# A change to a kernel

A Trainium2 kernel in Tile for eight cores. Each change is traced through the code before it is run; then its result is given, and at the end why.

## The inputs

From the reference program:

~~~python
D_MODEL = 1024
BATCH = 1
SEQ = 512
DEPTH = 1
MLA_HEADS = 8
MLA_Q_LORA = 256
MLA_KV_LORA = 256
MLA_NOPE = 64
MLA_ROPE = 32
MLA_V = 64
ROPE_THETA = 10000.0
DIL_PAIRS = ((128, 1), (512, 4), (2048, 16))
DIL_GROUPS = 3
DIL_HEADS_PER_GROUP = 4
DIL_HEAD_DIM = 128
DIL_HEADS = DIL_GROUPS * DIL_HEADS_PER_GROUP
MEM_LEN = 256
MEM_HEADS = 4
MEM_HEAD_DIM = 128
D_FF = 2816
N_BRANCHES = 3
Q_BLOCK = 128
EPS = 1e-5
ALPHA = (2 * DEPTH) ** 0.25
BETA = (8 * DEPTH) ** -0.25
MLA_OUT = MLA_HEADS * MLA_V
DIL_OUT = DIL_HEADS_PER_GROUP * DIL_HEAD_DIM
DIL_QKV = 3 * DIL_HEADS * DIL_HEAD_DIM
MEM_OUT = MEM_HEADS * MEM_HEAD_DIM
GATE_COLS = N_BRANCHES * D_MODEL
IN_SPLITS = (MLA_Q_LORA, MLA_KV_LORA, MLA_ROPE, DIL_QKV, MEM_OUT, GATE_COLS)
IN_COLS = MLA_Q_LORA + MLA_KV_LORA + MLA_ROPE + DIL_QKV + MEM_OUT + GATE_COLS
kernel_name = "hybrid_gated_mla_dilated_mem_encoder"
_first_inputs = setup_float32
_narrow_inputs = setup_float32
~~~

The reference program's inputs, by name, type and shape, before any split over the cores:

~~~text
x: bfloat16 [1, 512, 1024]
mem: bfloat16 [1, 256, 1024]
w_in: bfloat16 [1, 1024, 8736]
mla_q_norm: bfloat16 [1, 256]
mla_kv_norm: bfloat16 [1, 256]
w_uq: bfloat16 [1, 256, 768]
w_ukv: bfloat16 [1, 256, 1024]
w_mem_kv: bfloat16 [1, 1024, 1024]
w_br_mla: bfloat16 [1, 512, 1024]
w_br_dil: bfloat16 [1, 512, 1024]
w_br_mem: bfloat16 [1, 512, 1024]
w_o: bfloat16 [1, 1024, 1024]
ffn1_w_gate: bfloat16 [1, 1024, 2816]
ffn1_w_up: bfloat16 [1, 1024, 2816]
ffn1_w_down: bfloat16 [1, 2816, 1024]
ffn2_w_gate: bfloat16 [1, 1024, 2816]
ffn2_w_up: bfloat16 [1, 1024, 2816]
ffn2_w_down: bfloat16 [1, 2816, 1024]
ln1_g: bfloat16 [1, 1024]
ln1_b: bfloat16 [1, 1024]
ln2_g: bfloat16 [1, 1024]
ln2_b: bfloat16 [1, 1024]
ln3_g: bfloat16 [1, 1024]
ln3_b: bfloat16 [1, 1024]
~~~

## The kernel

This version passes the check below. Parts that the changes do not touch are left out, as marked.

~~~python
import contextlib
import numpy as np
import ml_dtypes
import concourse.bass as bass
from concourse.replica_groups import get_hbm_peer
from concourse import mybir
BF = mybir.dt.bfloat16
F32, FR = mybir.dt.float32, mybir.dt.float32r
I32 = mybir.dt.int32
AF = mybir.ActivationFunctionType
OP = mybir.AluOpType
AX = mybir.AxisListType
GROUPS = [list(range(8))]
ALPHA = 2.0 ** 0.25
EPS = 1e-5
CORE = ("core_a", "core_b", "hbm")
def input_shard_spec():
    return {
        "ffn1_w_gate": (None, None, CORE),
        "ffn1_w_up": (None, None, CORE),
        "ffn1_w_down": (None, CORE, None),
        "ffn2_w_gate": (None, None, CORE),
        "ffn2_w_up": (None, None, CORE),
        "ffn2_w_down": (None, CORE, None),
        "w_uq": (None, None, CORE),
        "w_ukv": (None, None, CORE),
    }
def _rope():
    pos = np.arange(512, dtype=np.float32)
    inv = (1.0 / (10000.0 ** (np.arange(0, 32, 2, dtype=np.float32) / 32))).astype(np.float32)
    ang = pos[:, None] * inv[None, :]
    cos, sin = np.cos(ang).T, np.sin(ang).T
    return np.concatenate([cos, cos, -sin, sin], 0).astype(np.float32)
# ... lines 34 to 36 left out
    scale = np.float32(96.0 ** -0.5)
# ... lines 38 to 54 left out
    sl = (2.0 ** (-8.0 * np.arange(1, 13, dtype=np.float32) / 12)).reshape(3, 4)
# ... lines 56 to 60 left out
def kernel(tc, ins, outs):
    nc = tc.nc
    V, S, G, PE, SP = nc.vector, nc.scalar, nc.gpsimd, nc.tensor, nc.sync
# ... lines 64 to 71 left out
    SYNC = mybir.DependencyInfo(mybir.DependencyClass.Sync, mybir.DependencyReason.DATA)
    with contextlib.ExitStack() as es:
        W = es.enter_context(tc.sbuf_pool(name="wts", bufs=1))
        A = es.enter_context(tc.sbuf_pool(name="acts", bufs=1))
        T = es.enter_context(tc.sbuf_pool(name="tmp", bufs=2))
        P = es.enter_context(tc.psum_pool(name="ps", bufs=1))
        es.enter_context(tc.manual_schedule())
        def mmp(shape=(128, 512), dt=F32, name="mm"):
            return P.tile(list(shape), dt, name=name, tag="mm", bufs=4)
        def accp(shape=(128, 512), dt=F32, name="acc"):
            return P.tile(list(shape), dt, name=name, tag="acc", bufs=2)
        def tpp(shape=(128, 1024), dt=BF, name="tp"):
            return P.tile(list(shape), dt, name=name, tag="tp", bufs=1)
        def stp(shape=(128, 512), dt=F32, name="st"):
            return P.tile(list(shape), dt, name=name, tag="st", bufs=1)
        def mm(o, lhsT, rhs, start, stop, **k):
            return PE.matmul(o, lhsT=lhsT, rhs=rhs, start=start, stop=stop, **k)
        def evac(eng, o, i, scale=None):
            if eng == "V":
                if scale is None:
                    return V.tensor_copy(o, i)
                return V.tensor_scalar(out=o, in0=i, scalar1=scale, scalar2=None, op0=OP.mult)
            if scale is None:
                return S.copy(o, i)
            return S.activation(o, i, AF.Copy, scale=scale)
        wsrc = W.tile([128, 512], BF, name="wsrc")
        V.memset(wsrc[:], 1.0)
        epst = W.tile([128, 1], F32, name="epst")
        V.memset(epst[:], EPS)
        def preload(func):
            d = T.tile([128, 1], F32, name="preload")
            S.activation(d[:], epst[:], func)
        def warm(n, cols=512):
            ps = mmp(name="warm")
            for i in range(n):
                mm(ps[:, :cols], wsrc[:, 0:128], wsrc[:, :cols], True, True)
        hold = []
        def load(o, i, **k):
            d = SP.dma_start(out=o, in_=i, **k)
            while hold:
                tc.add_manual_dep(d.ins, hold.pop().ins.name, SYNC)
            return d
        kp = "(k p) f -> p k f"
        x_nat = W.tile([128, 4, 1024], BF, name="x_nat", tag="xw")
        xv = ins["x"][0].rearrange("(t p) d -> p t d", p=128)
        wg1 = W.tile([128, 8, 352], BF, name="wg1", tag="wg")
        wu1 = W.tile([128, 8, 352], BF, name="wu1", tag="wu")
        cst = W.tile([128, 3, 128], BF, name="cst")
# ... lines 120 to 136 left out
        def load_down(i):
            wd = W.tile([128, 3, 1024], BF, name=f"wd{i}", tag="wd")
            src = ins[f"ffn{i}_w_down"][0]
            load(wd[:, 0:2, :], src[0:256, :].rearrange("(m p) d -> p m d", p=128))
            load(wd[0:96, 2, :], src[256:352, :])
            return wd
        wd1 = load_down(1)
        eyer = W.tile([128, 128], FR, name="eyer")
        lnt = W.tile([128, 6, 8], BF, name="lnt")
        ln_nat = W.tile([48, 128], BF, name="ln_nat")
        win = ins["w_in"][0].rearrange("(k p) c -> p k c", k=8)
        wdA, wdB, wdC = ([W.tile([128, 2, 4, 128], BF, name=f"wd{s}{i}", tag=f"wd{s}{i}") for i in range(n)] for s, n in (("A", 6), ("B", 2), ("C", 4)))
# ... lines 149 to 152 left out
        def load_half(t, i, src):
            load(t[i][:, bass.ds(half, 1)].unsqueeze(3), src)
        def load_dil(t, i, *gs):
            for n, g in enumerate(gs):
                load_half(t, i + n, dilh[:, bass.ds(half, 1), :, g, bass.ds(head, 1), :])
        def wk(t, i, dt):
            return t[i][:, dt // 4, dt % 4, :]
        rs_in = [A.tile([128, 8, 8, 32], BF, name=f"rsin{h}") for h in range(2)]
        rs_out = [A.tile([128, 8, 8, 32], BF, name=f"rsout{h}") for h in range(2)]
        h1own = A.tile([128, 2, 8, 32], BF, name="h1own")
        h1all = A.tile([128, 2, 8, 8, 32], BF, name="h1all")
        CH = ((0, 32), (32, 64))
        h2own = [A.tile([128, 8, b - a], BF, name=f"h2own{a}") for a, b in CH]
        h2all = h1all
        h1flat = h1all[:].rearrange("p h r d j -> p (h r d j)")
        split = lambda t: [t[:].rearrange("p s d j -> p (s d j)")[:, 1024 * i:1024 * i + 1024].rearrange("p (s d j) -> p s d j", s=8, d=4) for i in range(2)]
        c_own = A.tile([128, 5, 64], BF, name="c_own")
        c_all = A.tile([128, 8, 5, 64], BF, name="c_all")
        g_in = [A.tile([128, 8, 3, 32], BF, name=f"g_in{c}") for c in range(2)]
        g_all = [A.tile([128, 8, 3, 32], BF, name=f"g_all{c}") for c in range(2)]
        x_in = [A.tile([128, 8, 3, 32], BF, name=f"x_in{c}") for c in range(2)]
        x_all = [A.tile([128, 8, 3, 32], BF, name=f"x_all{c}") for c in range(2)]
        for c in range(2):
            G.memset(x_in[c][:], 0.0)
        f_in = [A.tile([128, 256], BF, name=f"f_in{a}") for a, b in CH]
        f_all = [h1flat[:, 2048 * c:2048 * c + 2048].rearrange("p (r f) -> p r f", r=8) for c in range(2)]
        km_own = A.tile([128, 2, 128], BF, name="km_own")
        km_rem = A.tile([128, 2, 128], BF, name="km_rem")
        shared = [km_rem[:], *[t[:] for t in wdA + wdB + wdC]] + [t[:] for t in rs_out] + [h1all[:], c_all[:]] + [t[:] for t in g_all + x_all]
        cc = es.enter_context(tc.collective(replica_groups=GROUPS, shared_outs=shared, sems=29))
        sems = list(cc.sems)
        def xchg(o, i, acquire=None, **kw):
            sem = sems.pop(0)
            inc = cc.remote_dma_broadcast_einops(o, i, remote_sem=sem, **kw)
            cc.wait_inc(sem, inc, acquire=[o if acquire is None else acquire])
        def pair(pieces, acquire, sources):
            sem, sent = sems.pop(0), sems.pop(0)
            for arm in tc.SwitchCoreId([mybir.EngineType.Pool], n=128):
                peer = get_hbm_peer(arm.pa)
                inc = loc = 0
                for o, i in pieces(arm.logical % 2):
                    cc.remote_dma(o, i, remote_sem=sem, local_sem=sent, pid=peer.peer_pid, routing_id=peer.peer_routing_id, dma_engine_mask=peer.peer_dma_mask)
                    inc += bin(peer.peer_dma_mask).count("1")
            cc.wait_inc(sent, inc, acquire_for_writing=sources)
            cc.wait_inc(sem, inc, acquire=acquire)
        def share(ts):
            pair(lambda h: [(t[:, h], t[:, h]) for t in ts], [t[:] for t in ts], [t[:] for t in ts])
        load_dil(wdA, 0, 3, 6, 0, 1, 2)
        load_half(wdA, 5, mqh[:, bass.ds(half, 1), :, bass.ds(head, 1), :])
# ... lines 202 to 204 left out
        xT = W.tile([128, 8, 2, 8, 32], BF, name="xT", tag="xtw")
        def transpose_x(t, hs=(0, 1)):
            for h in hs:
                tp = P.tile([128, 4, 16, 8], BF, name="tpx", tag=("acc", "tp", "st", "acc")[2 * (t % 2) + h], bufs=(2, 1, 1, 2)[2 * (t % 2) + h])
                for d in range(4):
                    PE.transpose(tp[:, d], x_nat[:, t, 128 * (4 * h + d):128 * (4 * h + d) + 128], ident)
                evac("VS"[(h + t) % 2], xT[:, 4 * h:4 * h + 4, t // 2, :, 16 * (t % 2):16 * (t % 2) + 16].rearrange("p d r j -> p d j r"), tp[:])
        class Ffn:
            def __init__(f, n, rhs, wg, wu, wd, rin, rout):
                f.n, f.rhs, f.w, f.wd, f.rin, f.rout = n, rhs, (wg, wu), wd, rin, rout
                f.hT = T.tile([128, 3, 8 * n], BF, name="hT")
                f.vv = []
            def gates(f, parts=((0, 4, (0, 1, 2)), (4, 8, (0, 1, 2)))):
                f.ps = [mmp((128, 2, 8 * f.n)) for _ in range(3)]
                for d0, d1, ms in parts:
                    for m in ms:
                        k = 128 if m < 2 else 96
                        for dt in range(d0, d1):
                            mm(f.ps[m][:k, 0, :], f.w[0][:, dt, 128 * m:128 * m + k], f.rhs(dt), dt == 0, dt == 7)
                for m in range(3):
                    k = 128 if m < 2 else 96
                    th = T.tile([128, 8 * f.n], F32, name="th")
                    S.activation(th[:k], f.ps[m][:k, 0, :], AF.Tanh, scale=0.5)
                    vv = T.tile([128, 8 * f.n], F32, name="vv", bufs=3)
                    V.scalar_tensor_tensor(out=vv[:k], in0=th[:k], scalar=1.0, in1=f.ps[m][:k, 0, :], op0=OP.add, op1=OP.mult)
                    f.vv.append(vv)
            def up(f, m, act=True):
                k = 128 if m < 2 else 96
                ps = f.ps[m]
                for dt in range(8):
                    mm(ps[:k, 1, :], f.w[1][:, dt, 128 * m:128 * m + k], f.rhs(dt), dt == 0, dt == 7)
                if act:
                    f.act(m)
            def up_all(f):
                for d0 in (0, 4):
                    for m in range(3):
                        k = 128 if m < 2 else 96
                        for dt in range(d0, d0 + 4):
                            mm(f.ps[m][:k, 1, :], f.w[1][:, dt, 128 * m:128 * m + k], f.rhs(dt), dt == 0, dt == 7)
                for m in range(3):
                    f.act(m)
            def act(f, m):
                k = 128 if m < 2 else 96
                V.tensor_tensor(out=f.hT[:k, m, :], in0=f.vv[m][:k], in1=f.ps[m][:k, 1, :], op=OP.mult)
            def down(f, engs, mids={}):
                def part(ps, c, o, ms):
                    for m in ms:
                        k = 128 if m < 2 else 96
                        mm(ps[:, o, :, :], f.wd[:k, m, 128 * c:128 * c + 128], f.hT[:k, m, :], m == 0, m == 2)
                first = [mmp((128, 2, 8, f.n)) for _ in range(2)]
                for i in range(2):
                    part(first[i], 2 * i, 0, (0, 1))
# ... lines 257 to 259 left out
                for i, (e, d, n) in enumerate(zip(engs, (0, 2, 4, 6, 7), (2, 2, 2, 1, 1))):
                    ps = first[i] if i < 2 else mmp((128, n, 8, f.n))
                    for o in range(n):
                        part(ps, d + o, o, (2,) if i < 2 and o == 0 else (0, 1, 2))
                    h, d0 = d // per, d % per
                    last = evac(e, f.rin[h][:, :, d0:d0 + n, :], ps[:].rearrange("p d r j -> p r d j"), scale=0.25)
                    if d0 + n == per:
                        xchg(f.rout[h], f.rin[h], rearrange="R p S d j -> S p R d j")
                    if i in mids:
                        mids[i]()
                return last
        def rs_start(res, nd=8, pool=None):
            acc = (pool or accp)((128, nd, 32))
            mm(acc[:], eyer[:], res, True, False)
            return acc
        def rs_sum(acc, rout, start=False):
            for r in range(8):
                mm(acc[:], ident, rout[:, r], start and r == 0, r == 7)
        def rs_tree(rout, res):
            t4 = T.tile([128, 4, 8, 32], F32, name="t4", tag="sb", bufs=1)
            y = T.tile([128, 8, 32], F32, name="yt", bufs=1)
            def half(eng, d):
                for o, a, b in ((t4[:, :, d], rout[:, 0:4, d], rout[:, 4:8, d]), (t4[:, 0:2, d], t4[:, 0:2, d], t4[:, 2:4, d]), (t4[:, 0, d], t4[:, 0, d], t4[:, 1, d])):
                    eng.tensor_tensor(out=o, in0=a, in1=b, op=OP.add)
            def last():
                V.tensor_tensor(out=y[:], in0=res, in1=t4[:, 0], op=OP.add)
            return y, half, last
        class Ln:
            def __init__(f, idx, pieces=1):
                f.idx, f.n, f.np = idx, 32, 0
                f.t1 = T.tile([128, 8, 32], F32, name="ln_t1")
                f.ysq = T.tile([128, 8, 32], BF, name="ysq")
                f.ybf = T.tile([128, 8, 32], BF, name="ybf")
                f.nd = 8 // pieces
            def add(f, y, psum=True, eng=V):
                sl = slice(f.nd * f.np, f.nd * f.np + f.nd)
                f.np += 1
                f.y = y
                if psum:
                    V.tensor_copy(f.t1[:, sl], y)
                    f.y, y = f.t1[:], f.t1[:, sl]
                S.activation(f.ysq[:, sl], y, AF.Square)
                eng.tensor_copy(f.ybf[:, sl], y)
            def stats(f):
                f.st = stp((128, 2, f.n))
                for k, src in enumerate((f.ybf, f.ysq)):
                    for dt in range(8):
                        mm(f.st[:, k, :], ones_d, src[:, dt, :], dt == 0, dt == 7)
            def finish(f, outv):
                f.part1()
                f.part2()
                f.scale()
                return f.shift(outv)
            def part1(f, pool=False):
                n = f.n
                var = T.tile([128, n], F32, name="var")
                musq = T.tile([128, n], F32, name="musq")
                f.rstd = T.tile([128, n], F32, name="rstd")
                if not pool:
                    S.activation(musq[:], f.st[:, 0, :], AF.Square)
                    V.tensor_tensor(out=f.t1[:], in0=f.y, in1=f.bc(f.st[:, 0, :]), op=OP.subtract)
                    V.scalar_tensor_tensor(out=var[:], in0=f.st[:, 1, :], scalar=EPS, in1=musq[:], op0=OP.add, op1=OP.subtract)
                    S.activation(f.rstd[:], var[:], AF.Sqrt)
                    V.tensor_tensor(out=f.t1[:], in0=f.t1[:], in1=f.gb(0), op=OP.mult)
                    return
                mean = T.tile([128, n], F32, name="meansb")
                V.tensor_copy(mean[:], f.st[:, 0, :])
                V.tensor_tensor(out=musq[:], in0=mean[:], in1=mean[:], op=OP.mult)
                halves = ((V, slice(0, 4)), (G, slice(4, 8)))
                for eng, sl in halves:
                    eng.tensor_tensor(out=f.t1[:, sl], in0=f.y[:, sl], in1=f.bc(mean[:])[:, sl], op=OP.subtract)
                V.scalar_tensor_tensor(out=var[:], in0=f.st[:, 1, :], scalar=EPS, in1=musq[:], op0=OP.add, op1=OP.subtract)
                S.activation(f.rstd[:], var[:], AF.Sqrt)
                for eng, sl in halves:
                    eng.tensor_tensor(out=f.t1[:, sl], in0=f.t1[:, sl], in1=f.gb(0)[:, sl], op=OP.mult)
            def part2(f):
                V.reciprocal(f.rstd[:], f.rstd[:])
            def bc(f, a):
                return a.unsqueeze(1).to_broadcast([128, 8, f.n])
            def gb(f, k):
                return lnt[:, 2 * f.idx + k, :].unsqueeze(2).to_broadcast([128, 8, f.n])
            def scale(f, sl=slice(0, 8), eng=V):
                eng.tensor_tensor(out=f.t1[:, sl], in0=f.t1[:, sl], in1=f.bc(f.rstd[:])[:, sl], op=OP.mult)
            def shift(f, outv, sl=slice(0, 8), eng=V):
                return eng.tensor_tensor(out=outv, in0=f.t1[:, sl], in1=f.gb(1)[:, sl], op=OP.add)
            def copy32(f, out32):
                G.tensor_tensor(out=f.t1[:], in0=f.t1[:], in1=f.gb(1), op=OP.add)
                G.tensor_scalar(out=out32, in0=f.t1[:], scalar1=ALPHA, scalar2=None, op0=OP.mult)
        class LnTok:
            def __init__(f):
                f.ysq = T.tile([128, 8, 32], BF, name="ysq")
                f.ybf = T.tile([128, 8, 32], BF, name="ybf")
                f.tp = tpp((128, 2, 128))
                f.st = stp((128, 2, 32))
                f.stt = T.tile([128, 2, 32], F32, name="stt")
            def add(f, d0, ys):
                nd = ys[0].shape[1]
                n = len(ys)
                for i in range(n):
                    sl = slice(d0 + nd * i, d0 + nd * i + nd)
                    V.tensor_copy(f.ybf[:, sl], ys[i][:])
                    S.activation(f.ysq[:, sl], ys[i][:], AF.Square)
            def stats(f):
                for k, src in enumerate((f.ybf, f.ysq)):
                    for dt in range(8):
                        mm(f.st[:, k, :], ones_d, src[:, dt, :], dt == 0, dt == 7)
                for dt in range(8):
                    q, e = dt // 2, dt % 2
                    PE.transpose(f.tp[32 * q:32 * q + 32, e, :], f.ybf[:, dt, :], ident)
            def part1(f):
                nv = T.tile([128, 1], F32, name="nvar")
                f.rstd = T.tile([128, 1], F32, name="rstd1")
                f.t1 = T.tile([128, 256], F32, name="ln_t1")
                V.transpose(out=f.stt[:].rearrange("p k t -> p (k t)"), in_=f.st[:].rearrange("p k t -> p (k t)"))
                m = f.stt[:, 0, 0:1]
                V.scalar_tensor_tensor(out=nv[:], in0=m, scalar=m, in1=f.stt[:, 1, 0:1], op0=OP.mult, op1=OP.subtract)
                S.activation(f.rstd[:], nv[:], AF.Sqrt, bias=epst[:], scale=-1.0)
                V.scalar_tensor_tensor(out=f.t1[:], in0=f.tp[:].rearrange("p a b -> p (a b)"), scalar=m, in1=gbt[:, 0, :], op0=OP.subtract, op1=OP.mult)
                V.reciprocal(f.rstd[:], f.rstd[:])
            def store(f, c, q0, nq):
                ps = slice(32 * q0, 32 * (q0 + nq))
                i = V.scalar_tensor_tensor(out=f_in[c][ps], in0=f.t1[ps], scalar=f.rstd[ps, 0:1], in1=gbt[ps, 1, :], op0=OP.mult, op1=OP.add)
                f.send(c, q0, nq)
                return i
            def send(f, c, q0, nq):
                ps = slice(32 * q0, 32 * (q0 + nq))
                xchg(f_all[c][ps], f_in[c][ps], repeat="R t f -> S t R f")
            def out(f, c, q0, nq):
                load(ov[c, q0:q0 + nq], f_all[c][32 * q0:32 * (q0 + nq)])
        ov = out[0].rearrange("(h j r) (q d) -> h q j r d", h=2, r=8, q=4)
        gbt = W.tile([128, 2, 256], BF, name="gbt")
        h1f = A.tile([128, 8, 64], FR, name="h1f")
        h2f = [A.tile([128, 8, b - a], FR, name=f"h2f{a}") for a, b in CH]
        xoT = A.tile([128, 8, 64], FR, name="xoT")
        warm(5)
        for h in range(2):
            transpose_x(0, (h,))
            transpose_x(1, (h,))
        fA = Ffn(32, lambda dt: xT[:, dt, 0], wg1, wu1, wd1, [rs_in[0][:]], [rs_out[0][:]])
        fA.gates(((0, 4, (0, 1)), (4, 8, (0, 1)), (0, 8, (2,))))
        fA.up_all()
# ... lines 401 to 407 left out
        for h in range(2):
            V.tensor_scalar(out=xoT[:, :, 32 * h:32 * h + 32], in0=xT[:, :, h, bass.ds(pid_v, 1), :].rearrange("p d r j -> p d (r j)"), scalar1=ALPHA, scalar2=None, op0=OP.mult)
        fB = Ffn(32, lambda dt: xT[:, dt, 1], wg1, wu1, wd1, [rs_in[1][:]], [rs_out[1][:]])
        fB.gates()
        preload(AF.Sqrt)
        accA = accp((128, 8, 32))
        rs_sum(accA, rs_out[0][:], True)
        yA = T.tile([128, 8, 32], F32, name="yt", bufs=1)
        V.tensor_tensor(out=yA[:], in0=xoT[:, :, 0:32], in1=accA[:], op=OP.add)
        lnA = Ln(0)
        lnA.add(yA[:], psum=False)
        tp = tpp((128, 48))
        PE.transpose(tp[:], ln_nat[:], ident[0:48, 0:48])
# ... lines 421 to 426 left out
        lnA.part2()
        lnA.scale()
        fB.up(2)
        h1A = lnA.shift(h1own[:, 0])
        xchg(h1all[:, 0], h1own[:, 0], repeat="R p d j -> S p R d j")
        lnA.copy32(h1f[:, :, 0:32])
        rsB = fB.down("SVSVS")
        accB = rs_start(xoT[:, :, 32:64])
        cng = W.tile([128, 4], BF, name="cng")
        load(cng[:, 0:2], ins["mla_q_norm"][0].rearrange("(k p) -> p k", p=128), allow_slow_non_contiguous=True)
        load(cng[:, 2:4], ins["mla_kv_norm"][0].rearrange("(k p) -> p k", p=128), allow_slow_non_contiguous=True)
        kcs = W.tile([128, 64], F32, name="kcs")
        load(kcs[64:128, :], kown_d[bass.ds(pid, 1), :, :])
        lm = W.tile([128, 64], F32, name="lm")
        load(lm[64:128, :], lmat_d[64:128, :])
        mem_nat = A.tile([128, 1024], BF, name="mem_nat")
        load(mem_nat[:], ins["mem"][0][bass.ds(half * 128, 128), :])
        wc = W.tile([128, 8, 576], BF, name="wc", tag="cw")
# ... lines 445 to 448 left out
        tqs = W.tile([128, 512], F32, name="tqs")
        wgt = W.tile([128, 8, 384], BF, name="wgt")
# ... lines 451 to 455 left out
        h1sel = A.tile([128, 2, 8, 2, 2, 32], BF, name="h1sel", tag="hs")
        qT = A.tile([128, 4, 2, 2, 64], BF, name="qT")
        kT = A.tile([128, 2, 2, 2, 2, 32], BF, name="kT")
        kv0T = A.tile([128, 2, 2, 256], BF, name="kv0T")
        v0 = A.tile([128, 4, 128], BF, name="v0")
        v12 = A.tile([128, 2, 2, 128], BF, name="v12")
        def select(hf):
            hv = h1all[:, hf].rearrange("p (u s b) d j -> p u s b d j", u=2, s=2)
            for u in range(2):
                V.tensor_copy(h1sel[:, :, :, hf, u, :], hv[:, u, bass.ds(half_v, 1), :, :, :].rearrange("p s b d j -> p (s b) d j"))
        def proj_kv0(hf, eng):
            pk = mmp((128, 2, 256))
            for k in range(2):
                for dt in range(8):
                    mm(pk[:, k, :], wk(wdA, k, dt), h1all[:, hf, :, dt, :], dt == 0, dt == 7)
            evac(eng, kv0T[:, :, hf, :], pk[:])
        def proj_q(hf, pq, q):
            for dt in range(8):
                mm(pq[:, q, :], wk(wdA, 2 + q, dt), h1sel[:, :, dt, hf].rearrange("p b u j -> p b (u j)"), dt == 0, dt == 7)
        def evac_q(hf, pq, eng):
            evac(eng, qT[:, :, hf], pq[:].rearrange("p q (b f) -> p q b f", b=2), scale=128.0 ** -0.5)
        def proj_k(hf, eng):
            pk = mmp((128, 2, 128))
            for g in range(2):
                for dt in range(8):
                    mm(pk[:, g, :], wk(wdB, g, dt), h1sel[:, :, dt, hf].rearrange("p b u j -> p b (u j)"), dt == 0, dt == 7)
            evac(eng, kT[:, :, :, hf].rearrange("p q b u j -> p q b (u j)"), pk[:].rearrange("p q (b f) -> p q b f", b=2))
        def gate_mm(pg, hf, b, d0):
            for dt in range(d0, d0 + 4):
                mm(pg[:], wgt[:, dt, 128 * b:128 * b + 128], h1all[:, hf, :, dt, :], dt == 0, dt == 7)
        def gate_act(pg, hf, b):
            return lambda: S.activation(g_in[hf][:, :, b, :], pg[:], AF.Tanh, scale=0.5)
        def proj_gate(hf, b):
            pg = mmp((128, 8, 32))
            gate_mm(pg, hf, b, 0)
            gate_mm(pg, hf, b, 4)
            return gate_act(pg, hf, b)
        def send_g(hf):
            f = lambda t: t[:].rearrange("p s b j -> p s (b j)")
            xchg(f(g_all[hf]), f(g_in[hf]), rearrange="R p S f -> S p R f", acquire=g_all[hf][:])
        select(0)
        proj_kv0(0, "S")
        pq = mmp((128, 4, 128))
        proj_q(0, pq, 0)
        rs_sum(accB, rs_out[1][:])
        lnB = Ln(0)
        lnB.add(accB[:])
        proj_q(0, pq, 1)
        proj_q(0, pq, 2)
        lnB.stats()
        h1B = lnB.finish(h1own[:, 1])
        proj_q(0, pq, 3)
        evac_q(0, pq, "S")
        proj_k(0, "S")
        xchg(h1all[:, 1], h1own[:, 1], repeat="R p d j -> S p R d j")
        G.tensor_copy(wc[:, :, 544:560], wc[:, :, 528:544])
        G.tensor_copy(wc[:, :, 560:576], wc[:, :, 512:528])
# ... lines 513 to 515 left out
        memT = A.tile([128, 8, 128], BF, name="memT")
        for h in range(2):
            tp = P.tile([128, 4, 128], BF, name="tpm", tag="mm", bufs=4)
            for d in range(4):
                PE.transpose(tp[:, d, :], mem_nat[:, 128 * (4 * h + d):128 * (4 * h + d) + 128], ident)
            evac("SV"[h], memT[:, 4 * h:4 * h + 4, :], tp[:])
        pg1 = mmp((128, 8, 32))
        gate_mm(pg1, 0, 1, 0)
        pc = stp((128, 5, 64))
        for t in range(5):
            k = 128 if t < 4 else 64
            o = pc[:, t, :] if t < 4 else pc[64:128, t, :]
            for dt in range(8):
                mm(o, wc[:, dt, 128 * t:128 * t + k], h1own[:, :, dt, :], dt == 0, dt == 7)
        c32 = A.tile([128, 4, 64], F32, name="c32")
        csq = A.tile([128, 4, 64], BF, name="csq")
        S.activation(csq[:], pc[:, 0:4, :], AF.Square)
        kt = A.tile([128, 64], F32, name="kt")
        V.tensor_tensor(out=kt[64:128, :], in0=pc[64:128, 4, :], in1=kcs[64:128, :], op=OP.mult)
        V.tensor_tensor(out=c32[:], in0=pc[:, 0:4, :], in1=cng[:].unsqueeze(2).to_broadcast([128, 4, 64]), op=OP.mult)
        pg0 = mmp((128, 8, 32))
        gate_mm(pg0, 0, 0, 0)
        pst = mmp((128, 3, 64))
        for q in range(2):
            for t in range(2):
                mm(pst[:, q, :], ones_c, csq[:, 2 * q + t, :], t == 0, t == 1)
        mm(pst[64:128, 2, :], lm[64:128, :], kt[64:128, :], True, True)
        gate_mm(pg0, 0, 0, 4)
        ga = [gate_act(pg0, 0, 0)]
        crs = A.tile([128, 128], F32, name="crs")
        S.activation(crs[:].rearrange("p (q j) -> p q j", q=2), pst[:, 0:2, :], AF.Sqrt, bias=epst[:])
        S.copy(c_own[64:128, 4, :], pst[64:128, 2, :])
        xchg(c_all[64:128, :, 4, :], c_own[64:128, 4, :], repeat="R p j -> S p R j")
        V.reciprocal(crs[:], crs[:])
        for q in range(2):
            cd = V.tensor_tensor(out=c_own[:, 2 * q:2 * q + 2, :], in0=c32[:, 2 * q:2 * q + 2, :],
                                 in1=crs[:, 64 * q:64 * q + 64].unsqueeze(1).to_broadcast([128, 2, 64]), op=OP.mult)
        xchg(c_all[:, :, 0:4, :], c_own[:, 0:4, :], repeat="R p t j -> S p R t j")
        hold.append(h1B)
        wuq = W.tile([128, 2, 128], BF, name="wuq")
        load(wuq[:, :, 0:96], ins["w_uq"][0].rearrange("(k p) c -> p k c", p=128))
        wukv = W.tile([128, 2, 128], BF, name="wukv")
# ... lines 558 to 560 left out
        slp = W.tile([128, 4], F32, name="slp")
        load(slp[:], slopes_d[bass.ds(pid, 1), :, :])
        dists = W.tile([128, 1152], BF, name="dists")
        load(dists[:], dist_d[bass.ds(half, 1), :, :])
        wbd = [W.tile([128, 4, 1024], BF, name="wbdil", tag="xtw"), W.tile([128, 4, 1024], BF, name="wbmem", tag="cw")]
        load(wbd[0][:], ins["w_br_dil"][0].rearrange("(h p) c -> p h c", p=128))
        wbm = W.tile([128, 4, 1024], BF, name="wbm", tag="xw")
        wbmv = ins["w_br_mla"][0].rearrange("(h p) c -> p h c", p=128)
        gate_mm(pg1, 0, 1, 4)
        ga += [gate_act(pg1, 0, 1), proj_gate(0, 2)]
        preload(AF.Tanh)
        for g in ga:
            g()
        send_g(0)
        select(1)
        proj_kv0(1, "S")
        G.tensor_copy(wuq[:, :, 96:112], wuq[:, :, 80:96])
        G.tensor_copy(wuq[:, :, 112:128], wuq[:, :, 64:80])
        ps = mmp((128, 2, 128))
        for dt in range(8):
            mm(ps[:, 0, :], wk(wdC, 2, dt), memT[:, dt, :], dt == 0, dt == 7)
        for dt in range(8):
            mm(ps[:, 1, :], memT[:, dt, :], wk(wdC, 3, dt), dt == 0, dt == 7)
        km = evac("S", km_own[:], ps[:])
        pair(lambda h: [(km_rem[:], km_own[:])], [km_rem[:]], [km_own[:]])
        hold.append(km)
        load(wbd[1][:], ins["w_br_mem"][0].rearrange("(h p) c -> p h c", p=128))
        load(wbm[:, 0:2, :], wbmv[:, 0:2, :])
        wo = [None] * 4 + [W.tile([128, 1024], BF, name=f"wo{k}") for k in range(4, 8)]
        for k in range(4, 8):
            load(wo[k][:], ins["w_o"][0][128 * k:128 * k + 128, :])
        qx = A.tile([128, 512], FR, name="qx")
        kx = A.tile([128, 512], FR, name="kx")
        vx = A.tile([128, 4, 2, 64], BF, name="vx")
        ps = mmp()
        for k in range(2):
            mm(ps[:], wuq[:, k, :], c_all[:, :, k, :], k == 0, k == 1)
        rj = lambda t, c: t[:].rearrange("p (r c j) -> p r c j", r=8, c=2)[:, :, c]
        for c in range(2):
            V.tensor_tensor(out=qx[:, 256 * c:256 * c + 256].rearrange("p (r j) -> p r j", r=8), in0=rj(ps, c), in1=rj(tqs, c), op=OP.mult)
        ps = mmp()
        for k in range(2):
            mm(ps[0:64, :], wukv[:, k, 0:64], c_all[:, :, 2 + k, :], k == 0, k == 1)
        S.copy(kx[0:64, :], ps[0:64, :])
        V.tensor_copy(kx[64:128, :].rearrange("p (r j) -> p r j", r=8), c_all[64:128, :, 4, :])
        ps = mmp((128, 4, 64))
        for t in range(4):
            for e in range(2):
# ... lines 609 to 612 left out
        bias = A.tile([128, 1152], F32, name="bias")
        class Mla:
            def __init__(f, c, t):
                f.c, f.t = c, t
            def s1(f):
                f.ps = mmp()
                mm(f.ps[:], qx[:, 256 * f.c + 128 * f.t:256 * f.c + 128 * f.t + 128], kx[:], True, True)
            def s2(f):
                nm = T.tile([128, 1], F32, name="nm")
                V.tensor_reduce(out=nm[:], in_=f.ps[:], axis=AX.X, op=OP.max, negate=True)
                f.pr = T.tile([128, 512], BF, name="pr", bufs=3)
                f.den = T.tile([128, 1], F32, name="den", bufs=3)
                S.activation(f.pr[:], f.ps[:], AF.Exp, bias=nm[:], accum_out=f.den[:])
            def s4(f, eng="V"):
                rd = T.tile([128, 1], F32, name="rd")
                V.reciprocal(rd[:], f.den[:])
                if eng == "S":
                    S.activation(f.pr[:], f.pr[:], AF.Copy, scale=rd[:])
                else:
                    V.tensor_scalar(out=f.pr[:], in0=f.pr[:], scalar1=rd[:], scalar2=None, op0=OP.mult)
            def s5(f, eng="S"):
                tp = tpx((128, 4, 128))
                for k in range(4):
                    PE.transpose(tp[:, k, :], f.pr[:, 128 * k:128 * k + 128], ident)
                f.pT = T.tile([128, 4, 128], BF, name="pT")
                evac(eng, f.pT[:], tp[:])
            def s7(f):
                po = accp((128, 128))
                for k in range(4):
                    mm(po[:], vx[:, k].rearrange("p e c -> p (e c)"), f.pT[:, k, :], k == 0, k == 3)
                f.last = S.activation(x_in[f.c][:, 4 * f.t:4 * f.t + 4, 2, :], po[:].rearrange("p (r j) -> p r j", r=4), AF.Copy, scale=slp[:, 3:4])
        class Dil:
            def __init__(f, c):
                f.c = c
            def s1(f):
                c = f.c
                f.ps0, f.ps1 = mmp(), mmp()
                q = lambda g: qT[:, g, c].rearrange("p b f -> p (b f)")
                mm(f.ps0[:], q(0), kv0T[:, 0].rearrange("p h f -> p (h f)"), True, True)
                for g in range(2):
                    for b in range(2):
                        mm(f.ps1[64 * b:64 * b + 64, 128 * g:128 * g + 128], qT[:, 1 + g, c, b], kT[:, g, b].rearrange("p h u j -> p (h u j)"), True, True)
            def s1m(f):
                for i, t in enumerate((km_own, km_rem)):
                    mm(f.ps1[:, 256 + 128 * i:384 + 128 * i], qT[:, 3, f.c].rearrange("p b f -> p (b f)"), t[:, 0, :], True, True)
            def s2(f):
                c = f.c
                sb = T.tile([128, 768], F32, name="sb", bufs=1)
                mx = T.tile([128, 4], F32, name="mx")
                nx = T.tile([128, 1], F32, name="nx")
                V.tensor_tensor_reduce(out=sb[:, 0:512], in0=f.ps0[:], in1=bias[:, 256 * (1 - c):256 * (1 - c) + 512], scale=1.0, scalar=-3.0e38, op0=OP.add, op1=OP.max, accum_out=mx[:, 0:1])
                gk = lambda a: a.rearrange("p (g k) -> p g k", g=2)
                V.tensor_tensor_reduce(out=gk(sb[:, 512:768]), in0=gk(f.ps1[:, 0:256]), in1=gk(bias[:, 768:1152])[:, :, 64 * (1 - c):64 * (1 - c) + 128], scale=1.0, scalar=mx[:, 0:1], op0=OP.add, op1=OP.max, accum_out=mx[:, 1:2])
                V.tensor_scalar(out=nx[:], in0=mx[:, 1:2], scalar1=-1.0, scalar2=None, op0=OP.mult)
                f.pr = T.tile([128, 1024], BF, name="prd")
                f.den = T.tile([128, 2], F32, name="dend")
                S.activation(f.pr[:, 0:768], sb[:], AF.Exp, bias=nx[:], accum_out=f.den[:, 0:1])
            def s2m(f):
                nxm = T.tile([128, 1], F32, name="nxm")
                V.tensor_reduce(out=nxm[:], in_=f.ps1[:, 256:512], axis=AX.X, op=OP.max, negate=True)
                S.activation(f.pr[:, 768:1024], f.ps1[:, 256:512], AF.Exp, bias=nxm[:], accum_out=f.den[:, 1:2])
            def s4(f, i=0):
                sl = (slice(0, 768), slice(768, 1024))[i]
                rd = T.tile([128, 1], F32, name="rdd")
                V.reciprocal(rd[:], f.den[:, i:i + 1])
                V.tensor_scalar(out=f.pr[:, sl], in0=f.pr[:, sl], scalar1=rd[:], scalar2=None, op0=OP.mult)
            def s5(f):
                tp = tpx((128, 6, 128))
                for k in range(6):
                    PE.transpose(tp[:, k, :], f.pr[:, 128 * k:128 * k + 128], ident)
                f.pT = T.tile([128, 6, 128], BF, name="pTd")
                evac("V", f.pT[:], tp[:])
            def s5m(f):
                tp = tpx((128, 2, 128))
                for k in range(2):
                    PE.transpose(tp[:, k, :], f.pr[:, 768 + 128 * k:896 + 128 * k], ident)
                f.pTm = T.tile([128, 2, 128], BF, name="pTm")
                evac("S", f.pTm[:], tp[:])
            def s7(f):
                po = accp((128, 2, 2, 2, 32))
                dil = po[:, 0].rearrange("p b u j -> p b (u j)")
                for k in range(4):
                    mm(po[:, 0], v0[:, k, :], f.pT[:, k, :], k == 0, False)
                for b in range(2):
                    for k in range(2):
                        mm(dil[:, b], v12[:, b, k, :], f.pT[:, 4 + k, 64 * b:64 * b + 64], False, b == 1 and k == 1)
                for k in range(2):
                    mm(po[:, 1], (km_own, km_rem)[k][:, 1, :], f.pTm[:, k, :], k == 0, k == 1)
                xv = x_in[f.c][:].rearrange("p (u s b) x j -> p u s b x j", u=2, s=2)
                for x in range(2):
                    f.last = evac("V", xv[:, :, bass.ds(half_v, 1), :, x, :].rearrange("p u s b j -> p (u s) b j"), po[:, x].rearrange("p b u j -> p u b j"), scale=0.5)
        def send_x(c):
            f = lambda t: t[:].rearrange("p s x j -> p s (x j)")
            xchg(f(x_all[c]), f(x_in[c]), rearrange="R p S f -> S p R f", acquire=x_all[c][:])
        def fill_gate(b):
            proj_gate(1, b)()
            if b == 2:
                send_g(1)
        pqs = []
        def fill_q(q):
            if q == 0:
                pqs.append(mmp((128, 4, 128)))
            proj_q(1, pqs[0], q)
            if q == 3:
                evac_q(1, pqs[0], "S")
        def fill_k():
            proj_k(1, "V")
            tp = mmp((128, 4, 128), BF)
            for k in range(4):
                PE.transpose(tp[:, k, :], kv0T[:, 1, k // 2, 128 * (k % 2):128 * (k % 2) + 128], ident)
            evac("V", v0[:], tp[:])
        def fill_v12():
            pv = []
            for b in range(2):
                pv.append(accp((128, 2, 128)))
                for dt in range(8):
                    for g in range(2):
                        mm(pv[b][:, g, :], h1sel[:, b, dt].rearrange("p h u j -> p (h u j)"), wk(wdC, g, dt), dt == 0 and g == 0, dt == 7 and g == 1)
            return lambda: [evac("V", v12[:, b], pv[b][:]) for b in range(2)]
        def fill_bias(c, eng):
            for g, (lo, hi) in enumerate((((256, 768), (832, 960), (1024, 1152)), ((0, 256), (768, 832), (960, 1024)))[c]):
                if eng is S:
                    S.activation(bias[:, lo:hi], dists[:, lo:hi], AF.Copy, scale=slp[:, g:g + 1])
                else:
                    eng.tensor_scalar(out=bias[:, lo:hi], in0=dists[:, lo:hi], scalar1=slp[:, g:g + 1], scalar2=None, op0=OP.mult)
        tpi = [0]
        def tpx(shape):
            tpi[0] += 1
            return P.tile(list(shape), BF, name="tpa", tag=("tp", "st")[tpi[0] % 2], bufs=1)
        fill_bias(0, S)
        fill_bias(1, G)
        gy = [A.tile([128, 2, 8, 32], F32, name=f"gy{c}", tag=("hs", f"gy{c}")[c]) for c in range(2)]
        ym = [T.tile([128, 8, 32], F32, name="ym", bufs=1) for c in range(2)]
        mrg = [A.tile([128, 8, 32], BF, name=f"mrg{c}") for c in range(2)]
        asel = [A.tile([128, 4, 2, 32], BF, name=f"asel{c}") for c in range(2)]
        msel = [A.tile([128, 4, 32], BF, name=f"msel{c}") for c in range(2)]
        def pick(c):
            G.tensor_copy(asel[c][:], x_all[c][:].rearrange("p (h s) x j -> p h s x j", s=2)[:, :, bass.ds(srcs_g, 1), 0:2, :].rearrange("p h s x j -> p h (s x) j"))
            mv = x_all[c][:, :, 2, :].rearrange("p (h e) j -> p h e j", e=2)
            G.tensor_tensor(out=msel[c][:], in0=mv[:, :, 0, :], in1=mv[:, :, 1, :], op=OP.add)
        def branch(w, src, pool):
            ps = pool((128, 8, 32))
            for c in range(8):
                for h in range(4):
                    mm(ps[:, c, :], w[:, h, 128 * c:128 * c + 128], src[:, h], h == 0, h == 3)
            return ps
        def branches(c, pools):
            return [branch(w, src, p) for w, src, p in zip((wbd[0], wbd[1], wbm), (asel[c][:, :, 0], asel[c][:, :, 1], msel[c]), pools)]
        def gating(c, ps):
            gv = g_all[c][:].rearrange("p r k j -> p (r k) j").rearrange("p (b d) j -> p b d j", b=3)
            y = gy[c]
            gated = lambda o, b, p: V.scalar_tensor_tensor(out=o, in0=gv[:, b], scalar=1.0, in1=p[:], op0=OP.add, op1=OP.mult)
            gated(y[:, 0], 1, ps[0])
            yield
            gated(y[:, 1], 2, ps[1])
            yield
            eng = (G, V)[c]
            eng.tensor_tensor(out=y[:, 0], in0=y[:, 0], in1=y[:, 1], op=OP.add)
            gated(ym[c][:], 0, ps[2])
            eng.tensor_tensor(out=mrg[c][:], in0=y[:, 0], in1=ym[c][:], op=OP.add)
            yield
        def w_out(c, acc, d0, n):
            for dt in range(n):
                for ct in range(8):
                    mm(acc[:, dt, :], wo[ct][:, 128 * (d0 + dt):128 * (d0 + dt) + 128], mrg[c][:, ct], False, dt == n - 1 and ct == 7)
        MA0, MA1, DA, MB0, DB, MB1 = Mla(0, 0), Mla(0, 1), Dil(0), Mla(1, 0), Dil(1), Mla(1, 1)
        def start(it):
            it.s1()
            it.s2()
        fill_k()
        start(MA0)
        start(MA1)
# ... lines 785 to 797 left out
        DA.s5()
        MA0.s7()
        MA1.s7()
        DA.s4(1)
        MB0.s1()
        fill_q(2)
        DA.s5m()
        DA.s7()
        send_x(0)
        pick(0)
        hold.append(DA.last)
        load(wbm[:, 2:4, :], wbmv[:, 2:4, :])
        for k, tag in enumerate(("wdA0", "wdA1", "wdB0", "wdB1")):
            wo[k] = W.tile([128, 1024], BF, name=f"wo{k}", tag=tag)
            load(wo[k][:], ins["w_o"][0][128 * k:128 * k + 128, :])
        fill_q(3)
        MB0.s2()
        fill_gate(0)
        DB.s1()
        DB.s1m()
        MB1.s1()
        MB0.s4("S")
        DB.s2()
        DB.s2m()
        MB1.s2()
        bA = [branch(wbd[0], asel[0][:, :, 0], mmp), branch(wbd[1], asel[0][:, :, 1], accp)]
        MB0.s5()
        DB.s4()
        DB.s4(1)
        fill_gate(1)
        MB1.s4()
        DB.s5()
        gA = gating(0, bA)
        next(gA)
        bA.append(branch(wbm, msel[0], mmp))
        DB.s5m()
        next(gA)
        MB0.s7()
        MB1.s5()
        next(gA)
        DB.s7()
        fill_gate(2)
        MB1.s7()
        acc2 = [rs_start(h1f[:, 4 * h:4 * h + 4, 0:32], 4, mmp) for h in range(2)]
        wg2 = W.tile([128, 8, 352], BF, name="wg2", tag="wg")
        wu2 = W.tile([128, 8, 352], BF, name="wu2", tag="wu")
        wg2v = ins["ffn2_w_gate"][0].rearrange(kp, k=8)
        load(wg2[:, 0:4, :], wg2v[:, 0:4, :])
        hold.append(MB1.last)
        load(wg2[:, 4:8, :], wg2v[:, 4:8, :])
        send_x(1)
        pick(1)
        preload(AF.Sqrt)
        l2 = [Ln(1, 2), Ln(1)]
        for h in range(2):
            w_out(0, acc2[h], 4 * h, 4)
            l2[0].add(acc2[h][:])
        warm(1)
        l2[0].stats()
        acc21 = rs_start(h1f[:, :, 32:64])
        bB = branches(1, (mmp, mmp, accp))
        l2[0].part1(True)
        l2[0].part2()
        for d0, d1 in ((0, 2), (2, 4), (4, 8)):
            sl = slice(d0, d1)
            l2[0].scale(sl)
            h2A = l2[0].shift(h2own[0][:, sl], sl)
            xchg(h2all[:, 0, :, sl], h2own[0][:, sl], repeat="R p d j -> S p R d j")
        hold.append(h2A)
        load(wu2[:], ins["ffn2_w_up"][0].rearrange(kp, k=8))
        wd2 = load_down(2)
        for k, nm in enumerate(("ln3_g", "ln3_b")):
            for q in range(4):
                load(gbt[32 * q:32 * q + 32, k, :], ins[nm][0][256 * q:256 * q + 256].unsqueeze(0).to_broadcast([32, 256]))
        l2[0].copy32(h2f[0][:])
        preload(AF.Tanh)
        for _ in gating(1, bB):
            pass
        F = [Ffn(32, lambda dt, c=c: h2all[:, c, :, dt, :], wg2, wu2, wd2,
                 [rs_in[0][:]] if c == 0 else split(rs_in[1]), [rs_out[0][:]] if c == 0 else split(rs_out[1])) for c in range(2)]
        o30 = A.tile([128, 8, 32], BF, name="o30")
        F[0].gates([(a, b, (0, 1, 2)) for a, b in ((0, 2), (2, 4), (4, 8))])
        w_out(1, acc21, 0, 8)
        preload(AF.Sqrt)
        l2[1].add(acc21[:])
        F[0].up(0)
        l2[1].stats()
        l2[1].part1()
        preload(AF.Tanh)
        F[0].up(1)
        l2[1].part2()
        l2[1].scale()
        F[0].up(2)
        l2[1].shift(h2own[1][:])
        xchg(h2all[:, 1], h2own[1][:], repeat="R p d j -> S p R d j")
        l2[1].copy32(h2f[1][:])
        F[0].down("VSVVS")
        F[1].gates()
        preload(AF.Sqrt)
        y, half, last = rs_tree(rs_out[0][:], h2f[0][:])
        half(G, slice(4, 8))
        half(V, slice(0, 4))
        F[1].up(0)
        F[1].up(1)
        last()
        n0 = Ln(2)
        n0.add(y[:], psum=False, eng=G)
        F[1].up(2)
        F[1].down("SSSSS", {-1: lambda: (n0.stats(), n0.part1()), 0: n0.part2, 1: lambda: (n0.scale(), n0.shift(o30[:]))})
        accs = [[rs_start(h2f[1][:, 0:4], 4)], [rs_start(h2f[1][:, 4 + 2 * i:6 + 2 * i], 2, (accp, mmp)[i]) for i in range(2)]]
        n1 = LnTok()
        tp = mmp((128, 2, 128), BF)
        for dt in range(8):
            PE.transpose(tp[32 * (dt // 2):32 * (dt // 2) + 32, dt % 2, :], o30[:, dt, :], ident)
        V.tensor_copy(f_in[0][:], tp[:].rearrange("p a b -> p (a b)"))
        n1.send(0, 0, 4)
        for h in range(2):
            nd = 4 // len(accs[h])
            for i, a in enumerate(accs[h]):
                rs_sum(a, F[1].rout[h][:, :, nd * i:nd * i + nd])
            n1.add(4 * h, accs[h])
        n1.stats()
        n1.part1()
# ... lines 921 to 928 left out
~~~

## The check

Each version is built for the chip and then run in the instruction-level simulator with its race detector on. The run must end, and the outputs must be finite and agree with the reference within bounds. A version can fail by a data race, a semaphore race, a deadlock, NaN or inf, wrong values, a read of memory that it has not written, or a refusal by the build. The simulator fills memory that was never written with NaN and refuses most reads of bytes that still belong to an earlier tile. Tile gives a tile its slot at its first write; tiles of one tag take their slots in the order in which the code first writes them, while other ready work may be reordered; a deadlock over slots is found when the kernel is built. The race detector takes semaphore waits and drains, with what follows from them, as order. Queue order serves between TensorE's matmuls and transposes, except in the row-tile case below; on another engine it does not order a compute instruction's write after an earlier compute instruction's read, whatever the distance. It also counts as data races, when nothing orders them, two engines on one PSUM bank and 32-partition quadrant, reads included; two matmuls from different row tiles of one tiling mode into one bank and quadrant; and two Pool instructions in which different Q7 cores both read or both write the same 16 partitions, the cores being counted from each operand's start partition. A wait on an engine's compute instruction covers its earlier compute instructions. Most reads of SBUF or PSUM bytes last written under another tensor's name are refused, padding included.

## Change 1, to the kernel above

~~~diff
--- before.py
+++ after.py
@@ -636,11 +636,15 @@
                     PE.transpose(tp[:, k, :], f.pr[:, 128 * k:128 * k + 128], ident)
                 f.pT = T.tile([128, 4, 128], BF, name="pT")
                 evac(eng, f.pT[:], tp[:])
-            def s7(f):
+            def s7(f, eng="S"):
                 po = accp((128, 128))
                 for k in range(4):
                     mm(po[:], vx[:, k].rearrange("p e c -> p (e c)"), f.pT[:, k, :], k == 0, k == 3)
-                f.last = S.activation(x_in[f.c][:, 4 * f.t:4 * f.t + 4, 2, :], po[:].rearrange("p (r j) -> p r j", r=4), AF.Copy, scale=slp[:, 3:4])
+                o, i = x_in[f.c][:, 4 * f.t:4 * f.t + 4, 2, :], po[:].rearrange("p (r j) -> p r j", r=4)
+                if eng == "S":
+                    f.last = S.activation(o, i, AF.Copy, scale=slp[:, 3:4])
+                else:
+                    f.last = V.tensor_scalar(out=o, in0=i, scalar1=slp[:, 3:4], scalar2=None, op0=OP.mult)
         class Dil:
             def __init__(f, c):
                 f.c = c
@@ -706,8 +710,6 @@
             xchg(f(x_all[c]), f(x_in[c]), rearrange="R p S f -> S p R f", acquire=x_all[c][:])
         def fill_gate(b):
             proj_gate(1, b)()
-            if b == 2:
-                send_g(1)
         pqs = []
         def fill_q(q):
             if q == 0:
@@ -769,7 +771,8 @@
             eng = (G, V)[c]
             eng.tensor_tensor(out=y[:, 0], in0=y[:, 0], in1=y[:, 1], op=OP.add)
             gated(ym[c][:], 0, ps[2])
-            eng.tensor_tensor(out=mrg[c][:], in0=y[:, 0], in1=ym[c][:], op=OP.add)
+            yield
+            V.tensor_tensor(out=mrg[c][:], in0=y[:, 0], in1=ym[c][:], op=OP.add)
             yield
         def w_out(c, acc, d0, n):
             for dt in range(n):
@@ -835,9 +838,10 @@
         MB0.s7()
         MB1.s5()
         next(gA)
+        preload(AF.Sqrt)
         DB.s7()
-        fill_gate(2)
-        MB1.s7()
+        next(gA)
+        MB1.s7("V")
         acc2 = [rs_start(h1f[:, 4 * h:4 * h + 4, 0:32], 4, mmp) for h in range(2)]
         wg2 = W.tile([128, 8, 352], BF, name="wg2", tag="wg")
         wu2 = W.tile([128, 8, 352], BF, name="wu2", tag="wu")
@@ -847,15 +851,16 @@
         load(wg2[:, 4:8, :], wg2v[:, 4:8, :])
         send_x(1)
         pick(1)
-        preload(AF.Sqrt)
         l2 = [Ln(1, 2), Ln(1)]
         for h in range(2):
             w_out(0, acc2[h], 4 * h, 4)
             l2[0].add(acc2[h][:])
-        warm(1)
         l2[0].stats()
         acc21 = rs_start(h1f[:, :, 32:64])
         bB = branches(1, (mmp, mmp, accp))
+        pg2 = mmp((128, 8, 32))
+        gate_mm(pg2, 1, 2, 0)
+        gate_mm(pg2, 1, 2, 4)
         l2[0].part1(True)
         l2[0].part2()
         for d0, d1 in ((0, 2), (2, 4), (4, 8)):
@@ -871,12 +876,14 @@
                 load(gbt[32 * q:32 * q + 32, k, :], ins[nm][0][256 * q:256 * q + 256].unsqueeze(0).to_broadcast([32, 256]))
         l2[0].copy32(h2f[0][:])
         preload(AF.Tanh)
-        for _ in gating(1, bB):
-            pass
+        gate_act(pg2, 1, 2)()
+        send_g(1)
         F = [Ffn(32, lambda dt, c=c: h2all[:, c, :, dt, :], wg2, wu2, wd2,
                  [rs_in[0][:]] if c == 0 else split(rs_in[1]), [rs_out[0][:]] if c == 0 else split(rs_out[1])) for c in range(2)]
         o30 = A.tile([128, 8, 32], BF, name="o30")
         F[0].gates([(a, b, (0, 1, 2)) for a, b in ((0, 2), (2, 4), (4, 8))])
+        for _ in gating(1, bB):
+            pass
         w_out(1, acc21, 0, 8)
         preload(AF.Sqrt)
         l2[1].add(acc21[:])
~~~

### Trace

1. Hunks in order.
- `Mla.s7` gains `eng`. With "V" the accumulator read becomes `V.tensor_scalar` into `x_in[c]`, scaled by `slp[:, 3:4]`.
- `fill_gate` loses `send_g(1)`, which is one `xchg` and one semaphore pop.
- `gating` gains a `yield` before the `mrg` add, and that add moves to V for both c.
- In the tail, `preload(AF.Sqrt)` moves up, `fill_gate(2)` (one mm tile) goes, a fourth `next(gA)` comes in, and `MB1.s7("V")` is used.
- The later `preload(AF.Sqrt)` and `warm(1)` (one mm tile) go. `pg2 = mmp(...)` with two `gate_mm` calls comes after `bB`.
- `gating(1, bB)` moves from before `F[0].gates` to after it. In its old place stand `gate_act(pg2, 1, 2)()` and `send_g(1)`.

2. Is the new V instruction in `s7` legal? Its input is fp32 PSUM, its output bf16 SBUF, and its scalar a `[128,1]` fp32 pointer `slp[:, 3:4]`, loaded much earlier by `load(slp[:], ...)`. One PSUM tensor input is within the limit that the Trainium skill's PSUM page gives for VectorE. The target `x_in[1][:, 4:8, 2, :]` is column 2, while `DB.s7` writes columns 0 and 1, so the bytes are disjoint. `hold.append(MB1.last)` still receives an instruction, because both arms set `f.last`. Legal.

3. Does the generator count still fit? The yields are now after y0, after y1, after ym and after mrg, four in all. The calls on `gA` are after `DB.s5`, after `DB.s5m`, after `MB1.s5` and after `DB.s7`, also four. `bA.append(...)` comes before the third call reads `ps[2]`, and the list is shared. `mrg[0]` is therefore written before `w_out(0, ...)` reads it. For c=1 the loop `for _ in gating(1, bB)` exhausts the generator. `mrg[0]` on V reads `y[:, 0]` written by G, a dependency that Tile sees. It closes on the fourth `next(gA)`.

4. Does `send_g(1)` still send written data? `g_in[1]` blocks 0 and 1 come from `fill_gate(0)` and `fill_gate(1)`, and block 2 from `gate_act(pg2, 1, 2)()`, directly before the send. The number of `xchg` calls is unchanged, so the 29 semaphores still suffice, and every core pops in the same order. The reader of `g_all[1]`, `gating(1, ...)`, is traced after `send_g(1)`.

5. Does `pg2` read `h1all[:, 1]` after it was overwritten? `h2all = h1all`, so `xchg(h2all[:, 0, :, sl], ...)` writes only half 0 (elements 0 to 2047 of the 4096). Half 1 is overwritten by `xchg(h2all[:, 1], ...)`, traced well after `gate_mm(pg2, 1, 2, 4)`, and by `f_all[1]`, later still. The receive goes through the collective's own acquire for that tile. `wgt` has its own tag. No overlap appears.

6. Activation tables: `preload` only touches a small temporary, and its move alters no values. Removing `warm(1)` takes away one mm tile that nobody reads.

7. PSUM slots, tag "mm", `bufs=4`. Before `acc2`, the last mm tiles are `bA[0]`, the pg of `fill_gate(1)`, and `bA[2]`. Their last readers are y0's `gated`, a tanh, and ym's `gated` (third `next`), all traced earlier. They free up.
- `acc2[0]` and `acc2[1]` take two slots.
- `l2[0].add` copies each with `V.tensor_copy(f.t1[:, sl], y)` and then uses `t1` only, so both free after those copies.
- `bB = branches(1, (mmp, mmp, accp))` takes the other two mm slots for `bB[0]` and `bB[1]`; `bB[2]` is in acc, next to `acc21`. The acc tag holds exactly two.
- `pg2` takes a slot of `acc2`, released by the copy. At this point the mm slots hold bB0, bB1, pg2, and one is free.

8. Who frees bB0 and bB1? Only `gated(y[:, 0], 1, ps[0])` and `gated(y[:, 1], 2, ps[1])` of `gating(1, bB)`. Previously that loop stood before `F[0].gates`; now it stands after it. `pg2` is freed by its tanh, which is traced before.

9. What does `F[0].gates` need? `f.ps = [mmp((128, 2, 8 * f.n)) for _ in range(3)]` is three tiles of 2 x 256 fp32 = 2 KiB, one bank each. The parts are `(0,2), (2,4), (4,8)`, each with ms (0, 1, 2).
- First part, m=0: dt 0 and 1 write ps[0], which takes the free slot.
- m=1: ps[1] takes pg2's slot after the tanh.
- m=2: the first write of ps[2] needs a third slot. Both remaining slots hold bB0 and bB1.

The group for ps[0] closes only with `dt == 7` in the last part, which follows the first write of ps[2] on PE.

10. Can V release bB0 in the meantime? In code order V's next work is `V.scalar_tensor_tensor(out=vv[:k], in0=th[:k], ..., in1=f.ps[m][:k, 0, :], ...)` for m=0, 1, 2, and only then gating(1). The first `vv` needs `th`, which needs ps[0] finished. The cycle is: ps[2]'s first write waits for bB0's release; the release waits for `gated` on V; that stands behind `vv` for m=0; that waits for ps[0]'s dt 4..7; and those matmuls stand on PE behind ps[2]'s first write. VectorE is a strict FIFO by the skill's PSUM page, so once the queue is in this order it does not resolve itself.

11. Could the order of V be changed at build time? `gating(1)`'s first op needs only bB0 and `g_all[1]`, neither of which depends on F[0], so a scheduler free to reorder could pull it ahead of `vv` and break the cycle. The kernel, however, enters `tc.manual_schedule()`, which points to the written order being kept. In the printed passing code each mm slot checked here is freed by instructions traced before its next use, so it shows no reliance on such reordering. This is the one remaining doubt.

12. Could another slot exist? The helper `mmp` fixes `bufs=4`; acc 2, tp 1 and st 1 fill the eight banks. acc's two are held by `acc21` and `bB[2]`, and tags do not share. The count of two held plus three wanted against four stands.

13. Weighing. The operands, `x_in`, the semaphore count, the generator trips and the `h1all` halves close. The move of `gating(1, bB)` behind `F[0].gates` leaves three bank-sized tiles wanting two free slots, with the release queued behind a consumer of the same gates. The forecast is a slot deadlock reported when the kernel is built, unless V is reordered across the written order.

Verdict before the run: it deadlocks (chance of passing: 14 in 100).

### Result

The version deadlocked.

~~~text
concourse.bass_interp.DeadlockException: Deadlock detected!
Tile mm_3257 (needed by I-3262, InstMatmult from kernel.py::88) is waiting for a slot of tag 'mm' (without tag= or offset=, a tile's tag is its name) of pool 'ps' (bufs=4); all of that tag's slots are held by mm_3100, mm_3133, mm_3255, mm_3256.
If the tiles on a line above must be live at the same time, raise bufs= for their tag or give some of them another tag.
Core 0, ins I-3263, InstMatmult from kernel.py::88 deadlocked waiting for instruction I-3262, InstMatmult from kernel.py::88 to start in instruction I-3263
Core 0, ins I-3264, InstMatmult from kernel.py::88 deadlocked waiting for instruction I-3263, InstMatmult from kernel.py::88 to start in instruction I-3264
Core 0, ins I-3270, InstMatmult from kernel.py::88 deadlocked waiting for instruction I-3269, InstMatmult from concourse/kernels/
~~~

## Trying a fix

Steps 8 to 10 found this fault. `mm_3257` is the third tile of `F[0].gates`, first written by `I-3262`; `mm_3255` and `mm_3256` are its first two, `mm_3100` and `mm_3133` are `bB[0]` and `bB[1]`. One of them has to be read out on V before the gates' `vv` work.

~~~diff
--- before.py
+++ after.py
@@ -882,6 +882,8 @@
                  [rs_in[0][:]] if c == 0 else split(rs_in[1]), [rs_out[0][:]] if c == 0 else split(rs_out[1])) for c in range(2)]
         o30 = A.tile([128, 8, 32], BF, name="o30")
+        gB = gating(1, bB)
+        next(gB)
         F[0].gates([(a, b, (0, 1, 2)) for a, b in ((0, 2), (2, 4), (4, 8))])
-        for _ in gating(1, bB):
+        for _ in gB:
             pass
         w_out(1, acc21, 0, 8)
~~~

The first step of `gating(1, bB)` reads `bB[0]` and needs only `g_all[1]`, sent before it, so its slot is released without any F[0] matmul. `bB[1]` plus three gate tiles make four. `F[0].down` then finds the slot of `bB[1]` and those of the gate tiles, read by `act`. V now waits for the gate exchange before `vv`, but every core's send precedes that wait. A race in the moved reads that the deadlock hid is the remaining risk. Chance of passing: 88 in 100.

The patched version passed the check.

The run confirms that reading out `bB[0]` ahead of `F[0].gates` clears the slot cycle and uncovers no second fault in the simulator; the patched version was not run on a chip. The patch cures the fault. It gives up a part of the change's delay: the first `gated` call, with its wait for `g_all[1]`, again stands on V before the `vv` work of `F[0]`, while the other steps stay behind it.

## Why change 1 failed

The rule, from the message, is that a tile waits until a slot of its tag is free. Before the change the whole loop `for _ in gating(1, bB)` stood ahead of `F[0].gates`, so the reads that free both "mm" slots of `bB` never waited for a matmul of the gates. One `next(gB)` there is enough: `bB[1]` and the three gate tiles fit `bufs=4`, and `bB[2]` sits in "acc".

On a chip. The build stops while the instructions are being ordered, so no program exists and nothing reaches a chip.

The trace in hindsight. Steps 8 to 10 decided it, and they hold. Step 12 holds as well: each gates tile fills one bank, and four "mm", two "acc", one "tp" and one "st" fill the eight.

Step 1 says that the `mrg` add moves to V for both c, but with `eng = (G, V)[c]` it already ran on V for c=1; nothing turns on this. Step 11 left open whether V could be reordered across the written order; the result settles that nothing rescued this build. The patched version passed with one release written ahead of the gates, which fits the count. The deciding lines are printed, and no deciding step leaned on a left-out one. The trace named no second fault.

To carry over. When the consumer of tiles is moved behind a block that takes several tiles of the same tag, count the tiles still held plus those the block opens before its first one is released, and compare with `bufs`. Then check whether the release stands, on its own engine, behind work that needs that block.
